# A change to a kernel

A Trainium2 kernel in raw Bass. Each change is traced through the code before it is run; then its result is given, and at the end why.

## The inputs

From the reference program:

~~~python
D_MODEL = 1024
BATCH = 1
SEQ = 512
DEPTH = 1
CHUNK = 64
D_MIX = D_MODEL
D_A = D_MIX // 2
D_B = D_MIX - D_A
H_A = 8
DH_A = D_A // H_A
H_B = 8
DH_B = D_B // H_B
SGU_BLOCK = 128
Q_BLOCK = 128
D_FF = 2816
N_SUB = 3
OFF_Z_A = 0
OFF_Q = 2 * D_A
OFF_K = OFF_Q + D_B
OFF_V = OFF_K + D_B
OFF_F = OFF_V + D_B
N_IN = OFF_F + H_B
EPS = 1e-6
NEG_INF = -1e30
_first_inputs = first_inputs
_narrow_inputs = first_inputs
D_MIX_2 = D_MODEL
D_RWKV = D_MIX_2 // 2
D_CONV = D_MIX_2 - D_RWKV
HEAD_SIZE = 64
N_HEADS = D_RWKV // HEAD_SIZE
LORA_W = 64
LORA_A = 64
LORA_G = 128
CONV_WIDTH = 31
D_SHIFT = 3 * D_RWKV + LORA_W + LORA_A + LORA_G
D_IN = D_SHIFT + 2 * D_CONV
RMS_EPS = 1e-6
GN_EPS = 64e-5
LN_EPS = 1e-5
DECAY_SCALE = math.exp(-0.5)
_first_inputs_2 = second_inputs
_narrow_inputs_2 = second_inputs
DEPTH_3 = 2
ROPE_THETA = 10000.0
A_HEADS = D_MODEL // 128
A_HEAD_DIM = 64
D_A_3 = A_HEADS * A_HEAD_DIM
IDX_HEADS = 8
IDX_DIM = 32
TOPK_MAX = 256
B_HEADS = D_MODEL // 256
def setup_inputs(seed=0):
    out = dict(first_inputs(seed))
    for name, value in second_inputs(seed + 1).items():
        if name != "x":
            out[name + "_2"] = value
    for name, value in third_inputs(seed + 2).items():
        if name != "x":
            out[name + "_3"] = value
    return out
def setup_inputs(seed=0):
    import zlib
    import numpy as np
    out = dict(_drawn_inputs(seed))
    spreads = {}
    factors = {'ffn1_norm_post_2': 2.754,
     'g_mix_3': 8.0,
     'lam_q1_3': 8.0,
     'lam_k1_3': 8.0,
     'lam_q2_3': 8.0,
     'lam_k2_3': 8.0,
     'g_subln_3': 25.296,
     'g_ffn_3': 8.0,
     'g_final_3': 8.881}
    for name, (base, spread) in spreads.items():
        noise = np.random.default_rng([zlib.crc32(name.encode()), seed]).standard_normal(out[name].shape)
        drawn = base * np.exp(spread * noise) if base else spread * noise
        out[name] = jnp.asarray(drawn.astype(out[name].dtype))
    for name, factor in factors.items():
        out[name] = (out[name] * factor).astype(out[name].dtype)
    return out
~~~

## The kernel

This version passes the check below. Parts that the changes do not touch are left out, as marked.

~~~python
from contextlib import ExitStack
import numpy as np
import concourse.bass as bass
from concourse import mybir
F32 = mybir.dt.float32
F32R = mybir.dt.float32r
BF16 = mybir.dt.bfloat16
ACT = mybir.ActivationFunctionType
ALU = mybir.AluOpType
AX = mybir.AxisListType.X
P = 128
S = 512
D = 1024
# ... lines 14 to 16 left out
NT = S // P
# ... lines 18 to 34 left out
    def add(self, name, k=1):
        self.n[name] = self.n.get(name, 0) + k
        return self.n[name]
class Chain:
    def __init__(self, eng, sem):
        self.eng, self.sem, self.n = eng, sem, 0
    def __call__(self, ins):
        self.n += 1
        ins.then_inc(self.sem, 1)
        self.eng.wait_ge(self.sem, self.n)
# ... lines 45 to 48 left out
    def until(self, n):
        self.eng.wait_ge(self.sem, n)
# ... lines 51 to 55 left out
def mix_sub(kind, name, pre, shift, post, layer=0):
    units = {
        "mix1": [("f1", 1), ("u1", 2), ("v1", 2), ("q1", 2), ("k1", 2), ("va1", 2)],
        "mix2": [("pc2", 4), ("lora2", 1), ("k2", 2), ("r2", 2), ("v2", 2)],
        "mix3": [(f"ik3_{layer}", 1), (f"iq3_{layer}", 1), (f"qa3_{layer}", 2), (f"ka3_{layer}", 2), (f"va3_{layer}", 2),
                 (f"qb3_{layer}", 2), (f"kb3_{layer}", 2), (f"vb3_{layer}", 2)],
    }[kind]
    return dict(kind=kind, name=name, pre=pre, shift=shift, post=post, layer=layer,
# ... lines 64 to 77 left out
def build_program(nc, T, plan):
    n_w = len(stream(plan))
    ctx = ExitStack()
    def sb(name, shape, dt=F32):
        return ctx.enter_context(nc.sbuf_tensor(name, shape, dt))
    with ctx:
        X = sb("X", [P, KD, S])
# ... lines 85 to 87 left out
        with nc.sbuf_tensor("A_HEAD", [P, 12, S], F32), nc.sbuf_tensor("AWH", [P, UNIT], F32R) as AWH, \
             nc.sbuf_tensor("AWL", [P, UNIT], F32R) as AWL:
            pass
        A = sb("A", [P, KF, S])
        R = sb("R", [P, S])
        R0 = sb("R0", [P, S])
        V = sb("V", [P, S])
        with nc.sbuf_tensor("DECAY", [P, S], F32R) as DECAY:
            pass
        SG = sb("SG", [P, 2, S])
        ONES = sb("ONES", [P, P])
        PV = sb("PV", [P, T["pv"].shape[1]])
        CV = sb("CV", [P, VECTORS * KD])
        CN = sb("CN", [P, T["cn"].shape[1]])
        sb("LINE", [P, 40])
        with nc.sbuf_tensor("EH", [P, KD, S], F32R) as EH, nc.sbuf_tensor("EL", [P, KD, S], F32R) as EL:
            pass
        E = sb("E", [P, 16, S])
        with nc.sbuf_tensor("HH", [P, KD, S], F32R) as HH, nc.sbuf_tensor("HL", [P, KD, S], F32R) as HL, \
             nc.sbuf_tensor("AH", [P, 2, 2, S], F32R) as AH, nc.sbuf_tensor("AL", [P, 2, 2, S], F32R) as AL:
            pass
        G = sb("G", [P, 24, S])
        ST = sb("ST", [P, 64])
        Y, SQ = A[:, 0:KD, :], A[:, KD:2 * KD, :]
        PS = [ctx.enter_context(nc.psum_tensor(f"PS{b}", [P, S], F32)) for b in range(8)]
# ... lines 113 to 117 left out
        cols, cn = T["cols"], T["cncols"]
        sems = {}
        def sem(name):
            if name not in sems:
                sems[name] = ctx.enter_context(nc.semaphore(name))
            return sems[name]
# ... lines 124 to 132 left out
        for s_, sub_ in enumerate(plan["subs"]):
# ... lines 134 to 137 left out
            w_ += sum(c for _, c in sub_["units"])
# ... lines 139 to 171 left out
        def ada_arrives(eng, a, i=0):
            if a < ADA_FIRST:
                eng.wait_ge(first_loaded[a], 16)
            else:
                n = a - ADA_FIRST
                eng.wait_ge(ada_loaded[n % ADA_SLOTS], 16 * (n // ADA_SLOTS + 1) + 16 // ADA_SLOTS * i)
        def out_wait(eng, t, n):
            if n < 2 * NT - 1:
                eng.wait_ge(out_done, t("out") + n + 1)
            else:
                eng.wait_ge(w_used, t("w"))
# ... lines 183 to 186 left out
        for s_, sub_ in enumerate(SUBS_):
# ... lines 188 to 191 left out
        def gains_arrive(eng, s):
            if s in MADE:
                eng.wait_ge(gains_ready, 2 * (MADE.index(s) + 1))
            else:
                eng.wait_ge(gains_loaded, 32 * (LOADED.index(s) + 1))
# ... lines 197 to 215 left out
        proj_evac, consts_ready = sem("proj_evac"), sem("consts_ready")
        IDENT = const("ident")
        def two_halves(x):
            flat = x.rearrange("p a s -> p (a s)")
            return [flat[:, 0:5 * S // 2], flat[:, 5 * S // 2:5 * S]]
# ... lines 221 to 237 left out
        def turn_plan(pairs, beside):
# ... lines 239 to 243 left out
            turns = [x for x in slots if x[0] == "turn"]
            last = {n: max(x for x, y in enumerate(turns) if y[1] == n) for n in range(len(pairs))}
            return slots, turns, last
        def turn_bank(t, slots, key):
            return PM[TURN_BANKS[(t("slots") + slots.index(key)) % 2]]
        def pe_attention(pe, t, pairs, before_scores=lambda n: None, before_turns=lambda: None, beside={}, add=None,
                         before_attend=lambda n: None, after_first=lambda: None):
            g0, e0 = t("pairs"), t("turns_done")
            slots, turns, last_turn = turn_plan(pairs, beside)
# ... lines 253 to 256 left out
            def additions(pair, x, i):
                added = pair["added"](x, i)
                for a, (left, right, c0) in enumerate(added):
                    last = nc.tensor.matmul(score_bank(x, i)[:, c0:c0 + right.shape[-1]], left, right, start=False,
# ... lines 261 to 285 left out
            def free_bank(key):
                s = slots.index(key)
# ... lines 288 to 292 left out
            def turn(n, k):
# ... lines 294 to 306 left out
                released.append((pt_evac, e0 + turns.index(("turn", n, k)) + 1))
            def attend(n):
# ... lines 309 to 316 left out
                for a, b in enumerate((0, 1, 3, 2)):
                    if b in needs:
                        pe.wait_ge(pt_evac, e0 + turns.index(("turn", n, needs[b])) + 1)
                    for x in heads:
                        rows = slice(64 * x, 64 * x + 64) if pair["two"] else slice(0, P)
                        last = nc.tensor.matmul(PM[BANK_O][rows, b * P:S], pair["v"](x, b),
                                                PT[:, x, K_AT[b]:K_AT[b] + S - b * P], start=a == 0, stop=a == NT - 1)
# ... lines 324 to 340 left out
            t.add("turns_done", len(turns))
        def act_attention(act, t, pairs, beside={}, between=lambda n: None, after_scores=lambda n: None):
            g0, e0 = t("pairs"), t("turns_done")
            slots, turns, last_turn = turn_plan(pairs, beside)
# ... lines 345 to 360 left out
            def copy_turned(n, k):
                if ("turn", n, k) not in slots:
                    return
                e = e0 + turns.index(("turn", n, k))
# ... lines 365 to 369 left out
                if len(to.shape) == 3:
# ... lines 371 to 384 left out
            t.add("turns_done", len(turns))
        def dve_attention(dve, t, pairs, chain, beside={}, between=lambda n: None, meanwhile=lambda n: None, weighed=lambda n: None):
            g0 = t("pairs")
            slots, turns, _ = turn_plan(pairs, beside)
# ... lines 389 to 441 left out
            t.add("turns_done", len(turns))
            dve.wait_ge(pv_evac, t("pairs"))
        def pe_bank(pe, t, j):
            if j >= 8:
                pe.wait_ge(proj_evac, t("proj") + j - 7)
            return j % 8
        TOKEN_BLOCKS = 3
        def pe_token_unit(pe, t, h, w, u, banks, free=lambda i: None, order=range(NT)):
            h["unit_arrives"](w + u)
            wh, wl = (x.rearrange("p (k c) -> p k c", k=4) for x in PLACE[w + u])
            for n, i in enumerate(order):
# ... lines 453 to 463 left out
        def act_token_blocks(act, t, used, evacuate, order=range(NT)):
            tokens = t.add("tokens", TOKEN_BLOCKS) - TOKEN_BLOCKS
            for n, i in enumerate(order):
# ... lines 467 to 493 left out
        def pool_mix1(pool):
# ... lines 495 to 498 left out
            pool.dma_start(WT1, T["sgu_w"]).then_inc(m1_loads, 16)
            for x, name in ((LNG, "ln_g"), (LNB, "ln_b"), (SGB, "sgu_b")):
                pool.dma_start(x, T[name]).then_inc(m1_loads, 16)
        def pe_mix1(pe, t, sub, h):
# ... lines 503 to 505 left out
            proj0 = t("proj")
            def gating_unit():
                pe.wait_ge(v_normed, 1)
                pe.wait_ge(wt_masked, 1)
                pe.wait_ge(proj_evac, proj0 + 17)
# ... lines 511 to 537 left out
            pe.wait_ge(proj_evac, t.add("proj", j))
# ... lines 539 to 553 left out
        def act_mix1(act, t, sub, h):
# ... lines 555 to 560 left out
            nc.scalar.activation(F2, F1, ACT.Abs).then_inc(proj_evac, 1)
            for n in (1, 2):
                done(n)
                for c in range(2):
                    m = 2 * (n - 1) + c
                    nc.scalar.activation(U1[:, m, :], PM[(1 + m) % 8][:], ACT.Gelu_apprx_tanh).then_inc(proj_evac, 1)
# ... lines 567 to 571 left out
            act_token_blocks(act, t, w + 5, lambda i: nc.scalar.activation(
                V1[:, i, :], PM[(5 + i) % 8][:], ACT.Gelu_apprx_tanh).then_inc(proj_evac, 1))
            split(w + 6)
            for n in (5, 6):
                done(n)
                for c in range(2):
                    m = 2 * (n - 5) + c
                    nc.scalar.activation(Q1[:, m, :], PM[(9 + m) % 8][:], ACT.Copy, scale=0.125).then_inc(proj_evac, 1)
# ... lines 580 to 583 left out
                    chain(nc.scalar.activation(ST1[:, :, 8], ST1[:, :, 7], ACT.Ln))
                    nc.scalar.activation(ST1[:, :, 8], ST1[:, :, 8], ACT.Exp, scale=-0.5).then_inc(ln_r0, 1)
                    chain(nc.scalar.activation(F2, F2, ACT.Exp, scale=-1.0))
                    nc.scalar.activation(F2, F2, ACT.Ln, bias=1.0).then_inc(lf_done, 1)
            for n in (7, 8):
                done(n)
                for c in range(2):
                    m = 2 * (n - 7) + c
                    nc.scalar.activation(K1[:, m, :], PM[(13 + m) % 8][:], ACT.Copy).then_inc(proj_evac, 1)
                split(w + n + 2)
            done(9)
            split(w + 11)
            for m in range(4):
                act.wait_ge(ya_ready, m + 1)
# ... lines 598 to 603 stand in the diff
                act.wait_ge(pv_evac, m + 1)
                nc.scalar.activation(SQ[:, m, :], YB1[:, m, :], ACT.Square).then_inc(sq_done, 1)
            def between(n):
                if n == -1:
                    h["rsqrt"](4, bank=PM[BANK_O])
                if n in (2, 3):
                    square(n - 2)
            act_attention(act, t, pairs_fox(), between=between)
            h["high"](Y, order=K_ORDER["mix1"], part=(0, 1, 2, 3))
            square(2)
            square(3)
            h["rsqrt"](4, bank=PM[1])
            h["high"](Y, order=K_ORDER["mix1"], part=(4, 5, 6, 7))
        def dve_mix1(dve, t, sub, h):
# ... lines 618 to 622 left out
            base = t("proj")
            for i in range(NT):
                dve.wait_ge(proj_evac, base + 6 + i)
# ... lines 626 to 652 left out
            chain(nc.vector.tensor_scalar(NCR, CN[:, 0:S], 0.0, None, ALU.mult))
# ... lines 654 to 666 left out
            t.add("proj", 21)
# ... lines 668 to 689 left out
        kinds_ = [sub_["kind"] for sub_ in plan["subs"]]
        QA3, KA3, VA3 = E[:, 0:4, :], E[:, 4:8, :], E[:, 8:12, :]
        QB3, KB3, VB3 = A[:, 0:4, :], A[:, 4:8, :], A[:, 12:16, :]
        PB3 = [[x[:, 0:3, :].rearrange("p a s -> p (a s)") for x in (E[:, 12:16, :], A[:, 16:19, :])], two_halves(G[:, 0:5, :])]
        IQ3, IK3, OB3 = A[:, 16:18, :], A[:, 18, :], G[:, 12:16, :]
        SC3 = A[:, 19:22, :].rearrange("p a s -> p (a s)")
        SC_AT = {1: 0, 2: 256, 3: 640}
        ROPE = {64: (G[:, 16, :], G[:, 17, :]), 32: (G[:, 18, :], G[:, 19, :])}
        TURN3 = [G[:, 20, :], G[:, 21, :], R0[:]]
        SIN3 = [V[:], R[:]]
        MK3 = G[:, 22:24, :].rearrange("p a s -> p (a s)").bitcast(BF16)
        W3 = sb("W3", [P, NT, 8])
        M8 = sb("M8", [P, 8])
        GLU_LAST = sb("GLU_LAST", [P, S + 30])
        LAM = sb("LAM", [P, 8])
# ... lines 705 to 710 stand in the diff
        sub_squared, sub_summed, sub_read, sub_r0 = (sem(n) for n in ("sub_squared", "sub_summed", "sub_read", "sub_r0"))
        dots_done, dots_read, weighed, keys_taken = (sem(n) for n in ("dots_done", "dots_read", "weighed", "keys_taken"))
        lam_in, lam_sum, lam_exp = sem("lam_in"), sem("lam_sum"), sem("lam_exp")
        TOPK = 128
        MARK = -3.0e38
        LAM_INIT = [0.8 - 0.6 * float(np.exp(-0.3 * layer)) for layer in range(2)]
        N_PROJ3 = 28
        ROPED = [(0, 0, 32, IK3)] + [(1, c, 32, IQ3[:, c, :]) for c in range(2)]
        for first_unit, x_ in ((2, QA3), (8, QB3), (4, KA3), (10, KB3)):
            for m_ in range(4):
                ROPED.append((first_unit + m_ // 2, m_ % 2, 64, x_[:, m_, :]))
        ROPED.sort(key=lambda r: (r[0], r[1]))
        ROUNDS = [(i, n) for i in (1, 2, 3) for n in range(TOPK // 8)]
        DOTS = [(i, hd) for i in (1, 2, 3) for hd in range(8)]
        SLOTS3 = [(3, 1), (4, 0), (4, 1), (5, 0), (5, 1), (6, 0), (7, 0), (8, 0)]
        DOTS_AFTER = {x: DOTS[3 * n:3 * n + 3] for n, x in enumerate(SLOTS3)}
        TAKES = {4: 3, 5: 4, 6: 7, 7: 9, 8: 8, 9: 4, 10: 2, 11: 2, 12: 3, 13: 1}
# ... lines 728 to 733 stand in the diff
        for u_ in range(1, U3):
            for c_ in (0, 1):
                AUX3 += [("dots", d) for d in DOTS_AFTER.get((u_, c_), [])]
        BANK3 = {key: 6 + n % 2 for n, key in enumerate(AUX3)}
        PROJ3, n_ = {}, 0
        for u_ in range(U3):
            k_ = {0: 2, 6: 0, 7: 4, 12: 0, 13: 4}.get(u_, 2)
            PROJ3[u_] = list(range(n_, n_ + k_))
            n_ += k_
        assert n_ == N_PROJ3
        def pair_diff(hd):
            return dict(two=False, q=lambda i: QB3[:, hd, i * P:(i + 1) * P], k=lambda w: KB3[:, hd, 0:w],
                        added=lambda x, i: [(IDB[:], MKB[:], i * P)], scale=0.125, v=lambda x, k: VB3[:, k, hd * P:(hd + 1) * P],
                        dest=OB3[:, hd, :], minus=LAM[:, 7:8], p=PB3, floor=FLOOR[:, :, hd])
        def pair_dsa(m):
            return dict(two=True, q=lambda i: QA3[:, m, i * P:(i + 1) * P], k=lambda w: KA3[:, m, 0:w],
                        added=lambda x, i: [(IDB[:], MK3[:, SC_AT[i]:SC_AT[i] + (i + 1) * P] if i else MKB[:], 0)],
                        scale=0.125, v=lambda x, k: VA3[:, k, (2 * m + x) * 64:(2 * m + x + 1) * 64],
                        dest=Y[:, m, :], minus=None, p=PB3)
        PAIRS3 = [pair_diff(hd) for hd in range(4)] + [pair_dsa(m) for m in range(4)]
        SUB_AT = {6: (0,)}
        def bank3(j):
            return j % 6 if j < 24 else 4 + (j - 24 + 2) % 4
        pool_t = Tally()
        def pool_mix3(pool, name):
            w0, hl0 = starts[name]
            pool.wait_ge(hl_done, hl0)
# ... lines 761 to 771 stand in the diff
                pool.tensor_tensor(to, x, SIN3[n % 2], ALU.add).then_inc(roped, 1)
                pool.wait_ge(roped, n_all)
        def pe_mix3(pe, t, sub, h):
            w, proj0, turns0, dots0 = t("w"), t("proj"), t("turns"), t("dots")
            def bank(j):
                if bank3(j) >= 6:
                    pe.wait_ge(dots_read, dots0 + len(DOTS))
                elif j >= 6:
                    pe.wait_ge(proj_evac, proj0 + (j - 5 if j < 24 else bank3(j) + 19))
                return PM[bank3(j)]
            def aux(key):
                n = AUX3.index(key)
                if n >= 2:
                    kind, before = AUX3[n - 2]
                    if kind == "dots":
                        pe.wait_ge(dots_read, dots0 + DOTS.index(before) + 1)
# ... lines 788 to 792 left out
            def dot(d):
                i, hd = d
                if d == DOTS[0]:
                    pe.wait_ge(roped, turns0 + 3)
                r0 = 32 * (hd % 4)
                nc.tensor.matmul(aux(("dots", d))[:, 0:(i + 1) * P], IQ3[r0:r0 + 32, hd // 4, i * P:(i + 1) * P],
                                 IK3[r0:r0 + 32, 0:(i + 1) * P], start=True, stop=True).then_inc(dots_done, 1)
            def between(u):
                def after(c):
                    if u == 1 and c == 0:
                        t.add("iw")
                        pe.wait_ge(proj_evac, proj0 + 2)
# ... lines 805 to 813 left out
            for u in range(1, U3):
# ... lines 815 to 817 left out
                elif u not in TOKENS3:
                    h["unit_arrives"](w + u)
                    h["project"](w + u, [bank(j) for j in PROJ3[u]], between=between(u))
                elif u < 12 and TOKENS3[u][1] == 0:
                    for x in range(2):
                        pe_token_unit(pe, t, h, w + u, x, [bank3(j) for j in PROJ3[u + 1]], lambda i: bank(PROJ3[u + 1][i]))
                        between(u + x)(0)
            t.add("turns", len(ROPED))
            t.add("dots", len(DOTS))
            t.add("proj", N_PROJ3)
            t.add("keys_taken")
            last_banks = [bank3(j) for j in PROJ3[13]]
            pe_token_unit(pe, t, h, w + 12, 0, last_banks, lambda i: bank(PROJ3[13][i]))
            def before_scores(n):
                if n < 4:
                    pe.wait_ge(roped, t("turns") - 3 + n)
                if n == 0:
                    pe.wait_ge(proj_evac, proj0 + 22)
                if n == 4:
                    pe.wait_ge(keys_taken, t("keys_taken"))
            def last_values():
                pe_token_unit(pe, t, h, w + 12, 1, last_banks, order=(3, 0, 1, 2))
                pe.wait_ge(proj_evac, t("proj") - 3)
# ... lines 841 to 854 left out
                    pe.wait_ge(sub_root, t.add("sub_root"))
                    for j in range(4):
                        rows = slice(32 * j, 32 * j + 32)
                        last = nc.tensor.matmul(PM[j][:], IDENT[rows, 32 * j:32 * j + 1].to_broadcast([32, P]), R[rows, :],
                                                start=True, stop=True)
                    last.then_inc(sub_spread, 1)
            pe_attention(pe, t, PAIRS3, before_scores, before_turns=lambda: pe.wait_ge(proj_evac, t("proj")), beside=SUB_AT, add=sums_of_squares, before_attend=spread_roots,
                         after_first=last_values)
            t.add("w", U3)
            t.add("sub_y", 4)
            def freed(i):
                if i == 1:
                    pe.wait_ge(pv_evac, t("pairs"))
                if i in (2, 3):
# ... lines 869 to 875 stand in the diff
                    act.wait_ge(dots_done, n)
                    if n > 2:
                        act.wait_ge(weighed, n - 2)
                    nc.scalar.activation(SG[:, n % 2, 0:(i + 1) * P], PM[BANK3["dots", (i, hd)]][:, 0:(i + 1) * P],
                                         ACT.Relu, scale=float(32 ** -0.5)).then_inc(dots_read, 1)
            def token_blocks(u):
                act_token_blocks(act, t, w + u + 1, lambda i: nc.scalar.activation(
                    TOKENS3[u][0][:, i, :], PM[bank3(PROJ3[u][i])][:], ACT.Copy).then_inc(proj_evac, 1))
            for u in range(U3 - 1):
                if u in TOKENS3 and TOKENS3[u][1]:
                    token_blocks(u)
                    read_dots(u, 0)
                    split(w + u + 2)
                    continue
                read_dots(u, 0)
                act.wait_ge(w_used, w + u + 1)
                read_dots(u, 1)
                split(w + u + 2)
                for c, j in enumerate(PROJ3[u]):
                    ps = PM[bank3(j)]
                    if u == 0 and c == 1:
                        ins = nc.scalar.activation(IW3, ps[0:8, :], ACT.Copy, scale=float(8 ** -0.5))
                    else:
                        n = [(r[0], r[1]) for r in ROPED].index((u, c))
                        if turns0 + n >= 3:
# ... lines 901 to 906 stand in the diff
                if u == 1:
                    act.wait_ge(iw_turned, t.add("iw"))
                    nc.scalar.activation(W3[:].rearrange("p i h -> p (i h)"), PM[BANK3["weights", 0]][:, 0:8 * NT], ACT.Copy)\
                        .then_inc(iw_taken, 1)
# ... lines 911 to 916 stand in the diff
                nc.scalar.activation(SQ[:, j, :], OB3[:, j, :], ACT.Square).then_inc(sub_squared, 1)
            def sub_squares(n):
                for j in {4: (0, 1), 5: (2, 3)}.get(n, ()):
                    sub_square(j)
            def last_block(i):
                nc.scalar.activation(VB3[:, i, :], PM[bank3(PROJ3[13][i])][:], ACT.Copy).then_inc(proj_evac, 1)
            def beside_scores(n):
                if n == -1:
                    act.wait_ge(token_done, t("tokens") + 1)
                    last_block(3)
                if n == 7:
                    act.wait_ge(sub_read, t.add("sub_read"))
                    h["chain"](nc.scalar.activation(R0[:], V[:], ACT.Ln))
                    nc.scalar.activation(R0[:], R0[:], ACT.Exp, scale=-0.5).then_inc(sub_r0, 1)
# ... lines 931 to 949 left out
                if m == 5:
                    act.wait_ge(pv_done, g0 + 8)
            h["high"](Y, given=KD, order=K_ORDER["mix3"], ready=ready)
        def dve_mix3(dve, t, sub, h):
            w, split, chain = t("w"), h["split"], h["chain"]
            turns0, dots0, proj0, layer = t("turns"), t("dots"), t("proj"), sub["layer"]
            dve.wait_ge(m3_loads, 64 * t.add("m3"))
            lam = cols[f"lam{layer}"]
            nc.vector.tensor_tensor(LAM[:, 0:2], PV[:, lam:lam + 2], PV[:, lam + 2:lam + 4], ALU.mult).then_inc(lam_in, 1)
            g_sub = col(f"g_sub{layer}", 0)
            chain(nc.vector.tensor_scalar(g_sub, g_sub, 1.0 - LAM_INIT[layer], None, ALU.mult))
            rounds = list(ROUNDS)
            def rope(n, r):
# ... lines 963 to 970 stand in the diff
            def weigh(i, hd):
                n = dots0 + DOTS.index((i, hd)) + 1
                dve.wait_ge(dots_read, n)
                relu, weight = SG[:, n % 2, 0:(i + 1) * P], W3[:, i, hd:hd + 1]
                if hd == 0:
                    ins = nc.vector.tensor_scalar(scores(i), relu, weight, None, ALU.mult)
                else:
                    ins = nc.vector.scalar_tensor_tensor(scores(i), relu, weight, scores(i), ALU.mult, ALU.add)
                ins.then_inc(weighed, 1)
                dve.wait_ge(weighed, n)
                if hd == 7:
                    chain(nc.vector.memset(SC3[0:64, SC_AT[i] + i * P + 64:SC_AT[i] + (i + 1) * P], -BIG))
            def take(i, n):
# ... lines 984 to 990 left out
            for u in range(U3 - 1):
                for n, r in turns_of(u - 1):
# ... lines 993 to 997 left out
                if u == 1:
                    dve.wait_ge(lam_exp, t.add("lam"))
                    chain(nc.vector.tensor_tensor(LAM[:, 7:8], LAM[:, 3:4], LAM[:, 2:3], ALU.subtract))
                    chain(nc.vector.tensor_scalar(LAM[:, 7:8], LAM[:, 7:8], -LAM_INIT[layer], None, ALU.add))
# ... lines 1002 to 1004 left out
            t.add("proj", N_PROJ3)
            t.add("turns", len(ROPED))
            t.add("dots", len(DOTS))
# ... lines 1008 to 1040 left out
        NC2 = S // CH
# ... lines 1042 to 1047 left out
        GLU = A[:, 8:12, :].rearrange("p a s -> p (a s)")[:, 0:3 * (S + TAPS - 1)].rearrange("p (m s) -> p m s", m=3)
# ... lines 1049 to 1078 left out
        CHUNKS2 = 14
# ... lines 1080 to 1089 left out
        for m_ in range(4):
            pe_steps += [("t", m_, 0, par) for par in PARS]
            dve_steps += [("ml", m_, 1)] + [("t", m_, 0, par) for par in PARS]
            for l_ in range(1, 6):
# ... lines 1094 to 1119 left out
                dve_steps += [("inv", m_, l_, par) for par in PARS if l_ < 5] + [("t", m_, l_, par) for par in PARS]
# ... lines 1121 to 1139 left out
        step_at = {e: {k: n + 1 for n, k in enumerate(x)} for e, x in (("pe", pe_steps), ("act", act_steps), ("dve", dve_steps))}
        def stepper(eng, name):
            order = {"pe": pe_steps, "act": act_steps, "dve": dve_steps}[name]
            at = [0]
            def raise_(ins, *key, landed=True):
# ... lines 1145 to 1147 left out
                if landed and name != "pe":
                    eng.wait_ge(step_sem[name], at[0])
            def after(who, *key):
                eng.wait_ge(step_sem[who], step_at[who][key])
            return raise_, after
        def glu(m, n):
            return GLU[:, m, n:n + S] if m < 3 else GLU_LAST[:, n:n + S]
# ... lines 1155 to 1160 left out
        def tap(eng, m, n):
            src, weight = glu(m, n), col("conv_dw", 4 * n + m)
            if n == 0:
                return eng.tensor_scalar(C2[:, m, :], src, weight, col("conv_b", m), ALU.mult, ALU.add)
            return eng.scalar_tensor_tensor(C2[:, m, :], src, weight, C2[:, m, :], ALU.mult, ALU.add)
        def pool_mix2(pool):
            w0, hl0 = starts["m2"]
            pool.wait_ge(w_used, w0)
            pool.dma_start(LU2, T["lora_up"]).then_inc(m2_loads, 16)
            pool.dma_start(GU2, T["g_up"]).then_inc(m2_loads, 16)
            pool.dma_start(LEVELS[:, 0:7 * CH + 160], T["levels"]).then_inc(m2_loads, 16)
# ... lines 1172 to 1177 left out
        def pe_mix2(pe, t, sub, h):
            w, proj0 = t("w"), t("proj")
# ... lines 1180 to 1213 left out
            t.add("proj", CHUNKS2)
# ... lines 1215 to 1234 left out
        def pe_pairs(pe, raise_, after):
            mm = nc.tensor.matmul
            def products(m, a):
# ... lines 1238 to 1246 left out
                for b in range(2):
                    for n in range(NT):
                        for c, to in enumerate(CHUNK_ROWS):
                            tk = slice(n * P + c * CH, n * P + (c + 1) * CH)
                            for par, ro in enumerate(CHUNK_ROWS):
# ... lines 1252 to 1263 left out
            def x_products(m, l, par):
                after("dve", "ml", m, l)
                after("dve", *(("inv", m, l - 1, par) if l > 1 else ("t", m, 0, par)))
# ... lines 1267 to 1293 left out
            def read_queries(m):
# ... lines 1295 to 1299 left out
                for n in range(NT):
                    for par, to in enumerate(CHUNK_ROWS):
                        for c, rows in enumerate(CHUNK_ROWS):
                            last = mm(tile(fill(c)[to, :], n), tz(par, n, 0, rows), au(m, par, 2, n, rows), start=True, stop=True)
                raise_(last, "r", m)
            def local_values(m):
                for n in range(NT):
                    for part in range(2):
                        for par, to in enumerate(CHUNK_ROWS):
                            for c, rows in enumerate(CHUNK_ROWS):
# ... lines 1310 to 1312 left out
            def merges(m):
                after("act", "yl", m)
                for n in range(NT):
                    for x in range(3):
                        for par, to in enumerate(CHUNK_ROWS):
                            for c, rows in enumerate(CHUNK_ROWS):
# ... lines 1319 to 1322 left out
            def token_rows(m):
                after("dve", "hat", m)
                pe.wait_ge(shifted, CHUNKS2)
# ... lines 1326 to 1434 left out
        def act_mix2(act, t, sub, h):
# ... lines 1436 to 1439 left out
            def evacuate(u):
                for c in range(2):
                    q = 2 * (u - 4) + c
                    ac(chunk_of(q), PM[unit_banks(u)[c]][:], ACT.Copy, scale=OM2[:, mu_of(q):mu_of(q) + 1]).then_inc(proj_evac, 1)
            for u in range(U2):
# ... lines 1445 to 1479 left out
                    raise_(ac(R0[:], R0[:], ACT.Exp, scale=-0.5), "kk r0", landed=False)
                    after("pe", "kk")
                    for m in range(4):
                        last = ac(TMP2[m], B2[:, m, :], ACT.Identity, scale=col("k_a", m), bias=OM2[:, 14 + m:15 + m])
                    raise_(last, "t2", landed=False)
                    for m in range(4):
                        last = ac(RKB2[:, m * P:(m + 1) * P], const("blocks"), ACT.Copy, scale=col("r_k", m))
                    raise_(last, "rkb", landed=False)
                    raise_(ac(INV2, DEC2, ACT.Exp, scale=DECAY), "inverse")
                    raise_(ac(DEC2, DEC2, ACT.Exp, scale=-DECAY), "decays", landed=False)
                elif u == 9:
                    for m in range(4):
                        after("pe", "bonus", m)
# ... lines 1493 to 1498 stand in the diff
                return x.rearrange("p (n c t) -> p n c t", c=2, t=CH)[:, :, c, :]
            def local_values(m):
                after("dve", "r", m)
                for c in range(2):
                    last = ac(chunks(V2[:, m, :], c), fill(c)[:, 4 * CH:8 * CH].rearrange("p (n t) -> p n t", t=CH), ACT.Copy)
                raise_(last, "yl", m, landed=False)
            def merges(m):
                after("pe", "mg", m)
                for c, dest in enumerate((B2, KK2)):
                    last = ac(dest[:, m, :], fill(c)[:], ACT.Copy)
                raise_(last, "mg", m, landed=False)
            for m in range(4):
                for l in range(1, 6):
# ... lines 1512 to 1553 left out
        def dve_mix2(dve, t, sub, h):
# ... lines 1555 to 1574 left out
            def shift(u):
                for c in range(2):
                    q = 2 * (u - 4) + c
                    dest = chunk_of(q)
                    dve.wait_ge(proj_evac, t("proj") + q + 1)
                    v.scalar_tensor_tensor(dest[:, 1:], PM[unit_banks(u)[c]][:, 0:S - 1], col("mu", mu_of(q)), dest[:, 1:],
# ... lines 1581 to 1645 left out
            t.add("proj", CHUNKS2)
# ... lines 1647 to 1703 left out
            t.add("proj", -CHUNKS2)
            shift(U2 - 1)
            t.add("proj", CHUNKS2)
            masked(0, 1, 0)
            masked(0, 1, 1)
            for m in range(4):
# ... lines 1710 to 1714 left out
                for l in range(1, 6):
# ... lines 1716 to 1728 left out
                    if l == 4:
                        dve.wait_ge(shifted, CHUNKS2)
# ... lines 1731 to 1734 left out
                    for par in range(2):
                        after("pe", "t", m, l, par)
                        if l < 5:
                            grow(0, par, "inv", m, l, par)
# ... lines 1739 to 1760 left out
            raise_(v.tensor_tensor(C2, C2, MU2.unsqueeze(1).to_broadcast([P, 4, S]), ALU.subtract), "c centred", landed=False)
# ... lines 1762 to 1789 left out
        def pool_gains(pool, s):
# ... lines 1791 to 1794 left out
            for c, to in enumerate(GAINS[s]):
                pool.dma_start(to, T["row_" + name][:, S * c:S * c + S]).then_inc(gains_loaded, 16)
        def pool_mixers(pool):
            for s, sub in enumerate(plan["subs"]):
# ... lines 1799 to 1810 left out
        for s_, sub_ in enumerate(plan["subs"]):
            n_sub_hl += 2 * KD if s_ else KD
            starts[sub_["name"]] = (n_sub_w, n_sub_hl)
            n_sub_w += sum(c for _, c in sub_["units"])
# ... lines 1815 to 1818 left out
        def _(sp):
            sp.dma_start(PV[:], T["pv"]).then_inc(params, 16)
            sp.dma_start(ONES[:], T["ones"]).then_inc(params, 16)
            if plan["ada"]:
                for a in range(ADA_FIRST):
                    sp.dma_start(ada_raw(a), T["ada"][a]).then_inc(first_loaded[a], 16)
                    if a == 1:
                        sp.dma_start(X[:], T["x"].rearrange("(m p) s -> p m s", p=P)).then_inc(x_loaded, 16)
            else:
                sp.dma_start(X[:], T["x"].rearrange("(m p) s -> p m s", p=P)).then_inc(x_loaded, 16)
            def load(w, i=0):
                if w >= 2:
                    sp.wait_ge(w_lo, w - 1 + i)
                src = T["w"][bass.ds(w + i, 1), :, :].rearrange("o p n -> (o p) n")
                sp.dma_start(RAW[:, w % 2, :], src).then_inc(raw_loaded[w % 2], 16)
            load(0)
            sp.dma_start(CN[:], T["cn"]).then_inc(cn_loaded, 16)
# ... lines 1836 to 1841 left out
            for i in range(NT):
                sp.wait_ge(out_ready, 2 * i + 2)
                sp.dma_start(T["out"][i * P:(i + 1) * P, :], HG[:, i, :]).then_inc(stored, 16)
            sp.wait_ge(stored, 16 * NT)
        @block.gpsimd
        def _(pool):
            if plan["ada"]:
                def load_ada(a, i=0):
                    pool.wait_ge(ada_used, a - ADA_SLOTS + 1 + i)
                    src = T["ada"][bass.ds(a + i, 1), :, :].rearrange("o p n -> (o p) n")
# ... lines 1852 to 1857 left out
            pool.dma_start(XT, T["xn"].rearrange("(t p) d -> p t d", p=P)).then_inc(xn_loaded, 16)
            pool_mixers(pool)
        @block.tensor
        def _(pe):
# ... lines 1862 to 1871 left out
            def project(w, banks, first=False, between=lambda c: None):
                wh, wl = blocks(w)
                xh, xl = halves(t("layer"))
# ... lines 1875 to 1933 left out
            def part(src, w, i, tokens, begins, ends):
                wh, wl = (x.rearrange("p (k c) -> p k c", k=2) for x in PLACE[w])
                for c in range(2):
                    for n, (xh, xl) in enumerate(src):
                        last = mm3(PS[2 * i + c][:], xh[:, tokens], xl[:, tokens], wh[:, n, c * S:(c + 1) * S],
                                   wl[:, n, c * S:(c + 1) * S], begins and n == 0, ends and n == 1)
# ... lines 1940 to 1960 left out
            def enter(s):
# ... lines 1962 to 1964 left out
                for half in range(2):
                    cols_ = slice(256 * half, 256 * half + 256)
                    for n, banks in enumerate(units):
# ... lines 1968 to 2093 left out
            for s, sub in enumerate(plan["subs"]):
                if s == 0:
                    pe.wait_ge(cv_read, 1)
                else:
                    t.add("layer")
# ... lines 2099 to 2107 left out
        def _(act):
# ... lines 2109 to 2125 left out
            def norm_in(order, following=lambda: None):
                if t("norms"):
                    act.wait_ge(stat_done, t("norms"))
                for j, m in enumerate(order):
# ... lines 2130 to 2134 left out
            def gains(s):
                for c, to in enumerate(GAINS[s]):
                    act.wait_ge(gains_made, 2 * MADE.index(s) + c + 1)
                    src = (PS[1 + c] if plan["subs"][s]["kind"] == "mix1" else PS[c])
                    nc.scalar.activation(to, src[:], ACT.Copy).then_inc(gains_ready, 1)
            def boundary(s, sub):
                post, onward = sub["post"], s + 1 < len(plan["subs"])
                last_w = t("w")
                def square_out(i):
                    if i:
                        act.wait_ge(sqh_done, t("sqh") + 2 * i)
                    for c in range(2):
                        out_wait(act, t, 2 * i + c)
                        nc.scalar.activation(JUNK[0][:, c * S:(c + 1) * S], PS[2 * i + c][:], ACT.Square,
# ... lines 2149 to 2277 left out
            for s, sub in enumerate(plan["subs"]):
# ... lines 2279 to 2293 left out
        def _(dve):
# ... lines 2295 to 2311 left out
            def low(src, shift=None, order=range(KD)):
                def one(m):
                    dve.wait_ge(hh_done, hh0 + list(order).index(m) + 1)
# ... lines 2315 to 2383 left out
            def boundary(s, sub):
# ... lines 2385 to 2387 left out
                def gained(i):
                    if i == 0:
                        gains_arrive(dve, s)
                    for c in range(2):
                        dve.wait_ge(sqh_done, t("sqh") + 2 * i + c + 1)
                        nc.vector.scalar_tensor_tensor(HG[:, i, c * S:(c + 1) * S], PS[2 * i + c][:], factor, GAINS[s][c],
# ... lines 2394 to 2398 left out
                def add_out(i):
                    if not post:
                        for c in range(2):
                            out_wait(dve, t, 2 * i + c)
                            to = XT[:, i, c * S:(c + 1) * S]
# ... lines 2404 to 2414 left out
                def normed(i):
# ... lines 2416 to 2424 left out
                    for c in range(2):
                        nc.vector.scalar_tensor_tensor(HG[:, i, c * S:(c + 1) * S], XT[:, i, c * S:(c + 1) * S], stat(i, 6), GAINS[s][c],
# ... lines 2427 to 2484 left out
            def ada_sums(a, i=0):
# ... lines 2486 to 2493 left out
                for n, half in enumerate((4, 2, 1)):
# ... lines 2495 to 2530 left out
            for s, sub in enumerate(plan["subs"]):
# ... lines 2532 to 2545 left out
def more_vectors(a, v):
    v["fox_b"] = np.concatenate([a["fox_b_f"][0], np.zeros(P - 8, np.float32)])
    v["gnorm_a"] = a["gnorm_a_g"][0]
    v["gnorm_b"] = a["gnorm_b_g"][0]
    for to, n in (("mu", "shift_mu"), ("w0", "w0"), ("a0", "a0"), ("k_k", "k_k"), ("k_a", "k_a"), ("gn_w", "gn_w"),
                  ("gn_b", "gn_b"), ("conv_b", "conv_b"), ("conv_ln_w", "conv_ln_w"), ("conv_ln_b", "conv_ln_b")):
        v[to] = a[n + "_2"][0]
    v["r_k"] = a["r_k_2"][0].reshape(-1)
    v["conv_dw"] = a["conv_dw_2"][0].reshape(-1)
    none = np.zeros(P - 64, np.float32)
# ... lines 2556 to 2558 left out
def constants():
    q, k = np.arange(P)[:, None], np.arange(P)[None]
    return {"ident": np.eye(P, dtype=np.float32),
            "pick": np.tile(np.eye(8, 8, dtype=np.float32), (16, 1)) * (np.arange(P) % 32 < 8)[:, None].astype(np.float32),
            "blocks": (q // 64 == k // 64).astype(np.float32),
            "centre": (q == k) - (q // 64 == k // 64).astype(np.float32) / np.float32(64),
            "later": np.concatenate([k[:, :64] > q % 64, k[:, :64] >= q % 64], axis=1).astype(np.float32),
            "causal": np.where(k <= q, 0.0, -BIG).astype(np.float32),
            "chunked": np.where(k // 64 <= q // 64, 0.0, -BIG).astype(np.float32)}
def more_arrays(a, plan):
# ... lines 2569 to 2572 left out
    if "mix1" in kinds:
        out["ln_g"], out["ln_b"] = rows(a["sgu_ln_g"][0]), rows(a["sgu_ln_b"][0])
        out["sgu_w"] = np.ascontiguousarray(a["sgu_w"][0].transpose(2, 0, 1))
        b = a["sgu_b"][0].reshape(4, 2, P)
        out["sgu_b"] = np.ascontiguousarray(np.repeat(b, 64, axis=1).transpose(1, 0, 2).reshape(P, S))
    if "mix2" in kinds:
        out["lora_up"] = np.concatenate([a["w_up_2"][0], a["a_up_2"][0]])
        q, k = np.arange(P)[:, None], np.arange(P)[None]
        q, k = q % 64, k[:, :64]
        out["levels"] = np.concatenate([(q >> l + 1 == k >> l + 1) & (k >> l & 1 == 1) & (q >> l & 1 == 0)
                                        for l in range(6)] + [q == k] + [np.arange(P)[:, None] // 64 == np.arange(32)[None]]
                                       + [-1.0 * (np.arange(P)[:, None] % 32 == np.arange(P)[None] // 64)], axis=1).astype(np.float32)
        out["g_up"] = np.ascontiguousarray(a["g_up_2"][0])
    if "mix3" in kinds:
# ... lines 2587 to 2594 stand in the diff
    v = np.asarray(v).reshape(-1, P)
    return v.T
def channel_units(w):
    k, n = w.shape
    return w.reshape(k // P, P, n // (2 * P), 2, P).transpose(2, 1, 3, 0, 4).reshape(-1, P, UNIT)
def token_units(w):
    return w.reshape(2, 4, P, 4 * P).transpose(0, 2, 1, 3).reshape(2, P, UNIT)
def down_units(w):
    return w.reshape(-1, 2, P, D).transpose(0, 2, 1, 3).reshape(-1, P, UNIT)
def gate_up_units(gate, up):
    both = np.stack([gate.reshape(KD, P, KF, P), up.reshape(KD, P, KF, P)])
# ... lines 2606 to 2614 stand in the diff
    f, w = {}, a["w_in"][0]
    for i in range(2):
        f[f"f1{i}_gu"] = lambda i=i: gate_up_units(a["ffn_w_gate"][0, i], a["ffn_w_up"][0, i])
        f[f"f1{i}_down"] = lambda i=i: down_units(a["ffn_w_down"][0, i])
        g = a[f"ffn{i + 1}_w_gu_2"][0]
        f[f"f2{i}_gu"] = lambda g=g: gate_up_units(g[:, :FF], g[:, FF:])
        f[f"f2{i}_down"] = lambda i=i: down_units(a[f"ffn{i + 1}_w_down_2"][0])
        f[f"f3{i}_gu"] = lambda i=i: gate_up_units(a["w_gate_3"][i], a["w_up_3"][i])
        f[f"f3{i}_down"] = lambda i=i: down_units(a["w_down_3"][i])
        w3 = a["w_in_3"][i]
        at = 0
        for name, n in (("qa", 512), ("ka", 512), ("va", 512), ("iq", 256), ("ik", 32), ("iw", 8),
                        ("qb", 512), ("kb", 512), ("vb", 512)):
            part = w3[:, at:at + n]
            at += n
            if name == "ik":
                ik = part
            elif name == "iw":
                f[f"ik3_{i}"] = lambda ik=ik, iw=part: channel_units(
# ... lines 2634 to 2640 stand in the diff
    f["u1"] = lambda: channel_units(w[:, 0:512])
    f["v1"] = lambda: token_units(w[:, 512:1024])
    f["q1"] = lambda: channel_units(w[:, 1024:1536])
    f["k1"] = lambda: channel_units(w[:, 1536:2048])
    f["va1"] = lambda: token_units(w[:, 2048:2560])
    f["m1_out"] = lambda: out_units(a["w_out"][0], OUT_ORDER["mix1"])
    w2 = a["w_in_2"][0]
    f["r2"] = lambda: channel_units(w2[:, 0:512])
    f["k2"] = lambda: channel_units(w2[:, 512:1024])
    f["v2"] = lambda: channel_units(w2[:, 1024:1536])
    f["lora2"] = lambda: channel_units(w2[:, 1536:1792])
    pc = w2[:, 1792:2816].reshape(D, 2, 4, P).transpose(0, 2, 1, 3).reshape(D, D)
    f["pc2"] = lambda: channel_units(pc)
    f["m2_out"] = lambda: out_units(a["w_out_2"][0], OUT_ORDER["mix2"])
    return f
def vectors(a):
    v = {"eps": np.full(P, EPS, np.float32), "c": a["c"][0], "silu_c": np.zeros(D, np.float32), "b_ada": a["b_ada"][0]}
# ... lines 2658 to 2668 left out
def laid_out(a, plan):
# ... lines 2670 to 2677 left out
    for name, x in c.items():
        cncols[name] = at
        at += x.shape[1]
# ... lines 2681 to 2683 left out
    arrays = {"w": w, "pv": pv, "cn": cn, "ones": np.ones((P, P), np.float32),
              "x": np.ascontiguousarray(a["x"][0].T), "xn": np.ascontiguousarray(a["x"][0])}
    for name, row in (("ffn1_post", a["ffn1_norm_post_2"][0]), ("ffn2_post", a["ffn2_norm_post_2"][0]),
                      ("mix_post", a["mix_norm_post_2"][0]), ("g_final", a["g_final_3"])):
        arrays["row_" + name] = np.ascontiguousarray(np.broadcast_to(row, (P, D)))
# ... lines 2689 to 2692 left out
def launch_parts(a, plan, nc):
    arrays, cols, cncols = laid_out(a, plan)
    T = {n: nc.dram_tensor("in_" + n, x.shape, mybir.dt.from_np(x.dtype), kind="ExternalInput").ap()
         for n, x in arrays.items()}
    T["out"] = nc.dram_tensor("out_x", (S, D), F32, kind="ExternalOutput").ap()
    T["cols"], T["cncols"] = cols, cncols
    build_program(nc, T, plan)
# ... lines 2700 to 2708 left out
~~~

## The check

Each version is built for the chip and then run in the instruction-level simulator with its race detector on. The run must end, and the outputs must be finite and agree with the reference within bounds. A version can fail by a data race, a semaphore race, a deadlock, NaN or inf, wrong values, a read of memory that it has not written, or a refusal by the build. The simulator fills memory that was never written with NaN and refuses most reads of bytes that still belong to an earlier tile.

## Change 1, to the kernel above

~~~diff
--- before.py
+++ after.py
@@ -598,6 +598,7 @@
                 nc.scalar.activation(SQ[:, m, :], YA1[:, m, :], ACT.Square).then_inc(sq_done, 1)
             act_token_blocks(act, t, w + 11, lambda i: nc.scalar.activation(
                 VA1[:, i, :], PM[(17 + i) % 8][:], ACT.Copy).then_inc(proj_evac, 1), (3, 0, 1, 2))
+            t.add("proj", 21)
             t.add("w", 11)
             split(w + 12)
             def square(m):
@@ -705,6 +706,7 @@
         IW3 = A[0:8, 19, :]
         SWAP = [(i + 16) % 32 for i in range(32)]
         m3_loads, swapped, roped = (sem(n) for n in ("m3_loads", "swapped", "roped"))
+        moved = sem("moved0"), sem("moved1")
         iw_turned, iw_taken = sem("iw_turned"), sem("iw_taken")
         sub_y, sub_root, sub_spread = sem("sub_y"), sem("sub_root"), sem("sub_spread")
         cos_done, sin_done = sem("cos_done"), sem("sin_done")
@@ -728,6 +730,13 @@
         TAKES_LATE = {0: 1, 1: 2, 2: 2}
         U3 = 14
         TOKENS3 = {6: (VA3, 0), 7: (VA3, 1), 12: (VB3, 0), 13: (VB3, 1)}
+        def swap_done(eng, layer, n):
+            if ROPED[n][2] == 64:
+                alike = [x for x, r in enumerate(ROPED) if r[2] == 64 and x % 2 == n % 2]
+                eng.wait_ge(moved[n % 2], 64 * (layer * len(alike) + alike.index(n) + 1))
+            else:
+                alike = [x for x, r in enumerate(ROPED) if r[2] == 32]
+                eng.wait_ge(swapped, layer * len(alike) + alike.index(n) + 1)
         def turns_of(u):
             return [(n, r) for n, r in enumerate(ROPED) if r[0] == u]
         AUX3 = [("lambda", 0), ("weights", 0)]
@@ -761,11 +770,11 @@
             pool.wait_ge(w_used, w0)
             for to, n in zip(ROPE[64] + ROPE[32], ("cos64", "sin64", "cos32", "sin32")):
                 pool.dma_start(to, T[n]).then_inc(m3_loads, 16)
-            n = pool_t.add("m3")
-            pool.wait_ge(m3_loads, 64 * n)
+            layer = pool_t.add("m3") - 1
+            pool.wait_ge(m3_loads, 64 * (layer + 1))
             for n, (_, c, size, to) in enumerate(ROPED):
                 x, n_all = TURN3[n % 3], pool_t.add("turns")
-                pool.wait_ge(swapped, n_all)
+                swap_done(pool, layer, n)
                 pool.tensor_tensor(x, x, ROPE[size][0], ALU.mult).then_inc(cos_done, 1)
                 pool.wait_ge(cos_done, n_all)
                 pool.wait_ge(sin_done, n_all)
@@ -869,7 +878,7 @@
                     pe.wait_ge(sub_y, t("sub_y") - (2 if i == 2 else 0))
             return (0, 2, 3, 1), freed
         def act_mix3(act, t, sub, h):
-            w, split, turns0, dots0 = t("w"), h["split"], t("turns"), t("dots")
+            w, split, turns0, dots0, proj0 = t("w"), h["split"], t("turns"), t("dots"), t("proj")
             def read_dots(u, c):
                 for i, hd in DOTS_AFTER.get((u, c), []):
                     n = dots0 + DOTS.index((i, hd)) + 1
@@ -901,6 +910,12 @@
                             act.wait_ge(roped, turns0 + n - 2)
                         ins = nc.scalar.activation(TURN3[n % 3], ps[:], ACT.Copy)
                     ins.then_inc(proj_evac, 1)
+                for n, r in turns_of(u):
+                    if r[2] == 64:
+                        act.wait_ge(proj_evac, proj0 + PROJ3[u][r[1]] + 1)
+                        act.wait_ge(roped, turns0 + n - 1)
+                        for p in range(0, P, 32):
+                            act.dma_start(SIN3[n % 2][p:p + 32], TURN3[n % 3][p ^ 32:(p ^ 32) + 32]).then_inc(moved[n % 2], 16)
                 if u == 0:
                     act.wait_ge(lam_sum, t.add("lam"))
                     nc.scalar.activation(LAM[:, 2:4], PM[BANK3["lambda", 0]][:, 0:2], ACT.Exp).then_inc(lam_exp, 1)
@@ -911,6 +926,7 @@
             t.add("w", U3)
             t.add("turns", len(ROPED))
             t.add("dots", len(DOTS))
+            t.add("proj", N_PROJ3)
             g0 = t("pairs")
             def sub_square(j):
                 act.wait_ge(pv_evac, g0 + j + 1)
@@ -963,8 +979,9 @@
                 dve.wait_ge(proj_evac, proj0 + PROJ3[r[0]][r[1]] + 1)
                 if turns0 + n >= 2:
                     dve.wait_ge(roped, turns0 + n - 1)
-                nc.vector.stream_shuffle(SIN3[n % 2], TURN3[n % 3], SWAP).then_inc(swapped, 1)
-                dve.wait_ge(swapped, turns0 + n + 1)
+                if r[2] == 32:
+                    nc.vector.stream_shuffle(SIN3[n % 2], TURN3[n % 3], SWAP).then_inc(swapped, 1)
+                swap_done(dve, layer, n)
                 nc.vector.tensor_tensor(SIN3[n % 2], SIN3[n % 2], ROPE[r[2]][1], ALU.mult).then_inc(sin_done, 1)
             def scores(i):
                 return SC3[:, SC_AT[i]:SC_AT[i] + (i + 1) * P]
@@ -1493,6 +1510,7 @@
                         raise_(ac(BV2[m], PM[BONUS_BANK[m]][:], ACT.Copy), "bonus", m, landed=False)
             split(w + U2 + 1)
             t.add("w", U2)
+            t.add("proj", CHUNKS2)
             def take(to, src, *key):
                 raise_(ac(to, src, ACT.Copy), *key, landed=False)
             def chunks(x, c):
@@ -2587,8 +2605,8 @@
         for n in (64, 32):
             inv = np.float32(10000.0) ** (-np.arange(0, n, 2, dtype=np.float32) / np.float32(n))
             row = np.arange(P)
-            angle = (np.arange(S, dtype=np.float32)[:, None] * inv[None]).T[row % n // 32 * 16 + row % 16]
-            sign = np.where(row % 32 < 16, -1.0, 1.0).astype(np.float32)[:, None]
+            angle = (np.arange(S, dtype=np.float32)[:, None] * inv[None]).T[row % (n // 2)]
+            sign = np.where(row % n < n // 2, -1.0, 1.0).astype(np.float32)[:, None]
             out[f"cos{n}"], out[f"sin{n}"] = np.cos(angle), np.sin(angle) * sign
     return out
 def columns(v):
@@ -2606,9 +2624,6 @@
     return both.transpose(3, 2, 0, 1, 4).reshape(KF, P, UNIT)
 def out_units(w, order):
     return down_units(w.reshape(KD, P, D)[order].reshape(D, D))
-def halves_met(w):
-    k, n = w.shape
-    return w.reshape(k, n // 64, 2, 2, 16).transpose(0, 1, 3, 2, 4).reshape(k, n)
 def padded(w, n):
     return np.concatenate([w, np.zeros((w.shape[0], n - w.shape[1]), w.dtype)], axis=1)
 def matrices(a):
@@ -2634,7 +2649,6 @@
                     np.concatenate([ik, ik, ik, ik, padded(iw, P)], axis=1))
             else:
                 lay = token_units if name in ("va", "vb") else channel_units
-                part = halves_met(part) if name in ("qa", "ka", "qb", "kb") else part
                 f[f"{name}3_{i}"] = lambda part=part, lay=lay: lay(part)
         f[f"m3{i}_out"] = lambda i=i: out_units(a["w_out_3"][i], OUT_ORDER["mix3"])
     f["f1"] = lambda: channel_units(padded(w[:, 2560:2568], 2 * P))
~~~

### Trace

1. Hunks in order.
- `act_mix1` gains `t.add("proj", 21)`.
- Two semaphores are created, `moved0` and `moved1`.
- `swap_done(eng, layer, n)` is new. It waits on `moved[n % 2]` for size 64 and on `swapped` for size 32.
- `pool_mix3` derives `layer` from its `m3` tally and calls `swap_done`.
- `act_mix3` takes `proj0`. For each 64-size turn it issues four DMAs from `TURN3[n % 3]` (G rows 20 and 21, or R0) to `SIN3[n % 2]` (V or R), and it later adds `N_PROJ3`.
- DVE `rope` shuffles only size 32 and waits through `swap_done`.
- `act_mix2` adds `CHUNKS2`.
- The host cos/sin tables change their row order and sign.
- `halves_met` and its one printed use disappear.

2. Numbering. `ROPED` sorts to n=0 (unit 0), n=1,2 (unit 1), 3,4 (unit 2), 5,6 (unit 3), 7,8 (unit 4), 9,10 (unit 5), 11,12 (unit 8), up to 17,18 (unit 11). That is 3 of size 32 and 16 of size 64. Odd 64-size turns are 3,5..17 and even ones 4,6..18, eight each. Four DMAs at 16 give 64 per turn. Turn 3 of layer 0 waits `moved[1]` >= 64, turn 11 waits 64*5 = 320, turn 17 waits 512. In layer 1, turn 3 waits 64*9 = 576. `swapped` runs 1,2,3, then 4,5,6, matching one increment per shuffle. The counts agree.

3. Can a later DMA fill an earlier count on `moved`? The DMA page of the Trainium skill warns that two transfers in flight on one semaphore can pass a wait early. Turns n and n+2 share a semaphore. DMAs of n+2 follow `act.wait_ge(roped, turns0 + n - 1)` evaluated at n+2, which is turns0+n+1, so the add of turn n is finished. That add follows the pool's `swap_done` and its `sin_done` wait, and the DVE multiply behind `sin_done` follows DVE's own `swap_done`. Both waiters are past before turn n+2 increments. Within one turn, 64 is reachable only when all four transfers have delivered their full 16.

4. Is the DMA source written and landed? ACT copies PSUM to `TURN3[n % 3]` with `.then_inc(proj_evac, 1)`. Before the DMA it waits `proj_evac >= proj0 + PROJ3[u][r[1]] + 1`, the completion count of that copy, provided ACT's `proj0` is right. DVE uses the same expression.

5. Is ACT's `proj` tally right? mix1 increments 1 (F2) + 4 (U1) + 4 (V1) + 4 (Q1) + 4 (K1) + 4 (VA1) = 21, and DVE adds 21. mix2 `evacuate` covers units 4 to 10 of the 11 units, 2 each, giving 14 = `CHUNKS2`; DVE nets 14 after its -14 and +14. mix3: `PROJ3` gives 2 for each of units 0 to 5 (12), 0 at 6, 4 at 7, 8 for units 8 to 11, 0 at 12, 4 at 13: 28. With the order mix1, mix2, mix3, layer 0 starts at 35 and layer 1 at 63. Whether left-out ACT lines read or add `proj` cannot be seen. The three additions mirror those of DVE.

6. Who overwrites the source during the DMA? The pool's in-place `pool.tensor_tensor(x, x, ROPE[size][0], ...)` comes after `swap_done(pool, layer, n)`, so the read has completed. ACT's refill by turn n+3 waits `roped` >= turns0+n+1, after that add. For turn 17 the source is R0, and its later `Ln` output at score step 7 lies beyond the rope chain that attention needs. No reader is left behind.

7. Who still uses the destination? For n=3, `SIN3[1]` was last used by turn 1: DVE shuffle and multiply, then the pool's add. `roped >= turns0+2` means turns 0 and 1 are added. For n=10, turn 8 is covered by turns0+9. For n=18, turn 16 is covered by turns0+17. DVE then reads V or R only after `moved`. Partition ranges 0, 32, 64, 96 are written once each, so all 128 rows are fresh.

8. Does the added ACT wait close a cycle? At unit 2 ACT needs `roped` turns0+2 for turn 3 and turns0+3 for turn 4, so turn 2 must be finished. DVE ropes unit 1 in its iteration 2; turn 2 needs an evacuation ACT made at u=1. ACT's earlier deliveries for DVE iteration 1 (`lam_exp` at u=0, `split`) precede this point. At unit 4, turns 7 and 8 need turns 5 and 6 done; DVE iteration 4 ropes them, and their `moved` DMAs were issued at ACT's unit 3. `read_dots(4, 0)` and `read_dots(4, 1)` come before ACT's DMA block, so any `weigh` that DVE places before those ropes is fed too. ACT's `weighed` wait inside `read_dots` may need DVE to pass rope(5) and rope(6), whose DMAs are already issued.

9. Last trips: at unit 8, turn 11 needs turn 9, roped in DVE iteration 6. At unit 11, turn 18 needs turn 16 from unit 10, roped in iteration 11. DVE iteration 12 ropes 17 and 18, using DMAs from ACT's unit 11; the loop reaches 12 because `U3 - 1` is 13. The `continue` branch skips the DMA block only at unit 7, which has no turns. Lines 993 to 997 are left out, so the order inside a DVE iteration is not visible, but every printed dependency points backwards.

10. Do pool and DVE agree on `layer`? The pool yields 0 then 1; DVE takes `sub["layer"]`. A plan starting at layer 1 would disagree, but the plan itself is left out. The full model with `DEPTH_3 = 2` gives 0 and 1 in order.

11. Is the arithmetic right? `p ^ 32` maps 0 to 32, 32 to 0, 64 to 96, 96 to 64: partner rows 32 apart within each 64-row head. The new angle is `row % 32` over 32 frequencies, with sign -1 where `row % 64 < 32`. Row 5 gets x5 cos - x37 sin; row 37 gets x37 cos + x5 sin. For size 32, `row % 16` and sign by `row % 32 < 16` equal the old tables, and `SWAP` still pairs rows 16 apart. Dropping `halves_met` puts weights of all four of qa, ka, qb, kb in natural order, so dot products over 64 rows keep their meaning.

12. Legality: the DMAs are SBUF to SBUF, fp32 to fp32, with no transpose or accumulate, issued from ACT, which the DMA page lists as an HWDGE issuer. Each side keeps partitions in dim 0, [32, 512]. Descriptors are far below 65,535. Two more semaphores are a small growth; the total is not visible.

13. Weighing: no fault was found. The riskiest new access is the DMA write into V or R beside the pool's add of turn n-2, closed by `act.wait_ge(roped, turns0 + n - 1)`. Remaining doubt lies in unseen ACT tally lines, the plan's layer order and lines 993 to 997. The forecast is a pass.

Verdict before the run: it passes the check (chance of passing: 87 in 100).

### Result

The version passed the check. It also gave the right result on a Trainium2 chip.

## Why change 1 passed

A near version failed with a semaphore race:

~~~text
SemaphoreRace: DVE (I-21678) waits for semaphore $182 moved >= 64, which can be met by Activation (I-17413) (incremented it to 16), Activation (I-17414) (incremented it to 32), Activation (I-17415) (incremented it to 48), Activation (I-17416) (incremented it to 64) and also by Activation (I-17416) (incremented it to 64), Activation (I-17419) (incremented it to 80), Activation (I-17420) (incremented it to 96), Activation (I-17421) (incremented it to 112): on hardware the wait may pass after either.
~~~

From that version to this one:

~~~diff
--- before.py
+++ after.py
@@ -706,5 +706,6 @@
         IW3 = A[0:8, 19, :]
         SWAP = [(i + 16) % 32 for i in range(32)]
-        m3_loads, swapped, roped, moved = (sem(n) for n in ("m3_loads", "swapped", "roped", "moved"))
+        m3_loads, swapped, roped = (sem(n) for n in ("m3_loads", "swapped", "roped"))
+        moved = sem("moved0"), sem("moved1")
         iw_turned, iw_taken = sem("iw_turned"), sem("iw_taken")
         sub_y, sub_root, sub_spread = sem("sub_y"), sem("sub_root"), sem("sub_spread")
@@ -731,9 +732,10 @@
         TOKENS3 = {6: (VA3, 0), 7: (VA3, 1), 12: (VB3, 0), 13: (VB3, 1)}
         def swap_done(eng, layer, n):
-            of_size = sum(r[2] == ROPED[n][2] for r in ROPED[:n + 1]) + layer * sum(r[2] == ROPED[n][2] for r in ROPED)
             if ROPED[n][2] == 64:
-                eng.wait_ge(moved, 64 * of_size)
+                alike = [x for x, r in enumerate(ROPED) if r[2] == 64 and x % 2 == n % 2]
+                eng.wait_ge(moved[n % 2], 64 * (layer * len(alike) + alike.index(n) + 1))
             else:
-                eng.wait_ge(swapped, of_size)
+                alike = [x for x, r in enumerate(ROPED) if r[2] == 32]
+                eng.wait_ge(swapped, layer * len(alike) + alike.index(n) + 1)
         def turns_of(u):
             return [(n, r) for n, r in enumerate(ROPED) if r[0] == u]
@@ -914,5 +916,5 @@
                         act.wait_ge(roped, turns0 + n - 1)
                         for p in range(0, P, 32):
-                            act.dma_start(SIN3[n % 2][p:p + 32], TURN3[n % 3][p ^ 32:(p ^ 32) + 32]).then_inc(moved, 16)
+                            act.dma_start(SIN3[n % 2][p:p + 32], TURN3[n % 3][p ^ 32:(p ^ 32) + 32]).then_inc(moved[n % 2], 16)
                 if u == 0:
                     act.wait_ge(lam_sum, t.add("lam"))
~~~

The weakest place is two consecutive 64-size turns in flight at once. ACT starts turn n after `act.wait_ge(roped, turns0 + n - 1)`, which proves turns up to n-2 finished and says nothing of turn n-1. Turn 4's four DMAs can therefore run beside turn 3's.

The near version counted both on one `moved`. Its message shows DVE's `moved >= 64` met by I-17413 to I-17416, or by I-17416 with I-17419, I-17420 and I-17421. The first four are likely turn 3's DMAs and the other three turn 4's. With turn 4's increments in the count, turn 3's transfers need not all have landed when DVE multiplies `SIN3[1]`.

Here `.then_inc(moved[n % 2], 16)` and the `alike` count in `swap_done` keep the parities apart. Turn 5 shares a semaphore with turn 3 but waits for `roped` at turns0+4. That add follows pool's own `swap_done` and, through `sin_done`, DVE's. No increment of turn 5 can meet a wait for turn 3.

The deciding rule is in the DMA skill page: DMAs in flight together complete in no fixed order, so where a wait is for the earlier one's count and not for the total of all in flight, each in-flight slot needs its own semaphore. The message reports such a wait: `moved >= 64` can be met by two different sets of increments. This version also ran correctly on the chip; the near one's chip run is not run.

The trace in hindsight. Step 3 decided it: it asked whether a later DMA can fill an earlier `moved` count, and closed that with the `roped` threshold turns0+n+1 at turn n+2, plus both waiters being past. Steps 2 and 7 support it: eight odd and eight even turns, 64 per turn, and destinations free by turns0+2, turns0+9 and turns0+17. Steps 5, 8, 9, 10 and 12 leaned partly on left-out lines: ACT's other tally uses, the order inside a DVE iteration, the plan's layer order and the semaphore total. The pass settles these for this plan in the simulator and in the build; the chip result shows right values there, not that every schedule was tried.

To carry over. When engine work is replaced by DMAs counted on a semaphore, find how many groups the issuing waits let fly together, and check that a group's semaphore gets no later increment until every waiter on the earlier count has passed or all the increments that count includes have been made.
